# A change to a kernel

A Trainium2 kernel in raw Bass. Each change is traced through the code before it is run; then its result is given, and at the end why.

## The inputs

From the reference program:

~~~python
D_MODEL = 2048
BATCH = 1
SEQ = 256
DEPTH = 1
N_HEADS = 16
QK_NOPE_DIM = 128
QK_ROPE_DIM = 64
V_HEAD_DIM = 128
Q_LORA_RANK = 768
KV_LORA_RANK = 512
CONV_CHANNELS = D_MODEL
CONV_WIDTH = 31
CONV_PAD = CONV_WIDTH // 2
D_FF = 5632
ROPE_THETA = 10000.0
NORM_EPS = 1e-6
Q_BLOCK = 128
POS_OFFSET_MAX = 1024
COLS_CONV = 2 * CONV_CHANNELS
COLS_QDOWN = Q_LORA_RANK
COLS_KVDOWN = KV_LORA_RANK
COLS_KROPE = QK_ROPE_DIM
COLS_GATE_CONV = D_MODEL
COLS_GATE_MLA = D_MODEL
IN_COLS = COLS_CONV + COLS_QDOWN + COLS_KVDOWN + COLS_KROPE + COLS_GATE_CONV + COLS_GATE_MLA
IN_SPLITS = list(np.cumsum([COLS_CONV, COLS_QDOWN, COLS_KVDOWN, COLS_KROPE, COLS_GATE_CONV]).tolist())
kernel_name = "hybrid_conformer_mla_gated_encoder"
~~~

The reference program's inputs, by name, type and shape:

~~~text
x: float32 [1, 256, 2048]
positions: int32 [1, 256]
ffn1_norm_g: float32 [1, 2048]
ffn1_w_gate: float32 [1, 2048, 5632]
ffn1_w_up: float32 [1, 2048, 5632]
ffn1_w_down: float32 [1, 5632, 2048]
mix_norm_g: float32 [1, 2048]
w_in: float32 [1, 2048, 9536]
conv_w_dw: float32 [1, 31, 2048]
conv_b_dw: float32 [1, 2048]
conv_ln_g: float32 [1, 2048]
conv_ln_b: float32 [1, 2048]
conv_w_pw_out: float32 [1, 2048, 2048]
mla_q_norm_g: float32 [1, 768]
mla_w_uq: float32 [1, 768, 3072]
mla_kv_norm_g: float32 [1, 512]
mla_w_ukv: float32 [1, 512, 4096]
mla_w_o: float32 [1, 2048, 2048]
w_out: float32 [1, 2048, 2048]
ffn2_norm_g: float32 [1, 2048]
ffn2_w_gate: float32 [1, 2048, 5632]
ffn2_w_up: float32 [1, 2048, 5632]
ffn2_w_down: float32 [1, 5632, 2048]
final_norm_g: float32 [2048]
~~~

## The kernel

This version passes the check below. Parts that the changes do not touch are left out, as marked.

~~~python
from contextlib import ExitStack
import numpy as np
import concourse.bass as bass
from concourse import mybir
F32 = mybir.dt.float32
F32R = mybir.dt.float32r
I32 = mybir.dt.int32
ALU = mybir.AluOpType
ACT = mybir.ActivationFunctionType
AX = mybir.AxisListType
P = 128
T = 256
D = 2048
KT = D // P
D_FF = 5632
FT = D_FF // P
N_HEADS = 16
PAIRS = N_HEADS // 2
ROPE = 64
KV_RANK = 512
Q_RANK = 768
KVT = KV_RANK // P
QT = Q_RANK // P
TAPS = 31
PAD = TAPS // 2
HEAD_DIM = P + ROPE
SOFTMAX_SCALE = float(HEAD_DIM) ** -0.5
EPS = 1e-6
WIDE = 512
DEEP = 2
SLOTS = 4
UNIT = WIDE * DEEP
AHEAD = SLOTS
HALVED = 3
ROUNDER = 1.5 * 2.0 ** 23
PI_BELOW = 3.1415925
TWO_PI_PARTS = (6.25, 17.0 / 512.0, -1.7821788787841797e-05, 3.968374073792802e-09)
class Group:
    def __init__(self, kind, stage, i, width, deep, u0):
        self.kind, self.stage, self.i, self.width, self.deep, self.u0 = kind, stage, i, width, deep, u0
        self.n = deep // DEEP
        self.last = u0 + self.n - 1
        self.pair = 0
        self.act_before = 0
        self.dve_before = 0
        self.turn = 0
        self.turns = 0
class Turn:
    def __init__(self, hi_before, lo_before, hi, lo):
        self.hi_before, self.lo_before, self.hi, self.lo = hi_before, lo_before, hi, lo
ON_ACT = ("gate", "glu_gate", "sig_conv", "sig_mla")
TURNS = {"up": (2, 1, 1), "resid": (2, 2, 2), "glu": (2, 1, 0), "kv": (2, 2, 2), "q1": (2, 2, 2),
         "qrope": (2, 1, 1), "merge": (2, 1, 1)}
TURN_AFTER = {"kv": 4, "q1": 5}
LATE_TURN_AFTER = 11
class Plan:
    def __init__(self):
        self.groups, self.turns, self.units = [], [], []
# ... lines 59 to 123 left out
    def more_turns(self, n, hi, lo):
        first = len(self.turns)
        for _ in range(n):
            self.turns.append(Turn(self.his, self.los, hi, lo))
            self.his += hi
            self.los += lo
        return first
    def stage(self, name):
        return [g for g in self.groups if g.stage == name]
    def at(self, name):
        return self.stage(name)[0].u0
def encoder(nc, streams, xt_in, x_in, pos_in, gains_in, final_in, taps_in, const_in, freq_in, out):
    plan = Plan()
    groups, turns, units = plan.groups, plan.turns, plan.units
    n_units = len(units)
    H0 = plan.heads
    M0 = plan.at("mla_out")
    with ExitStack() as ctx:
        def sb(name, shape, dt=F32, stack=ctx):
            return stack.enter_context(nc.sbuf_tensor(name, shape, dt))
        def sem(name):
            return ctx.enter_context(nc.semaphore(name))
# ... lines 146 to 162 left out
        taps = sb("taps", [P, KT, TAPS + 1])
# ... lines 164 to 190 left out
        active = prod[:, :, :].rearrange("p a (b t) -> p (a b) t", b=2)
        sb("before_hidden", [P, 256])
        outs = ExitStack()
        hidden = sb("hidden", [P, FT, 2, T], F32R, outs)
        final_gain = sb("final_gain", [P, D], F32, outs)
        outs.close()
        outs = ExitStack()
        x0_squares = sb("x0_squares", [P, 2, D], F32, outs)
        sb("before_xt", [P, FT * 2 * T - KT * T - 2 * D], F32, outs)
        xt = sb("xt", [P, KT, T], F32, outs)
        outs.close()
        padded = sb("padded", [P, KT, T + 2 * PAD])
        conv = padded[:, :, PAD:PAD + T]
        sb("before_attn", [P, 32])
        outs = ExitStack()
        attn = sb("attn", [P, KT, 2, T], F32R, outs)
        outs.close()
        outs = ExitStack()
        scratch = sb("scratch", [P, PAIRS, 4, T], F32, outs)
        outs.close()
        conv_acc = scratch[:, 4:8, 1, :]
        conv_prod = (scratch[:, 4:8, 2, :], scratch[:, 4:8, 3, :])
        merged = sb("merged", [P, KT, 2, T], F32R)
        sig_conv = sb("sig_conv", [P, 2, D])
        outs = ExitStack()
        cq_raw = sb("cq_raw", [P, 2, Q_RANK], F32, outs)
        kr = sb("kr", [P, 2, ROPE], F32, outs)
        kr_cos = sb("kr_cos", [P, 2, ROPE], F32, outs)
        kr_sin = sb("kr_sin", [P, 2, ROPE], F32, outs)
        k_rot = sb("k_rot", [P, 2, 2, ROPE], F32, outs)
        outs.close()
        sig_mla = sb("sig_mla", [P, 2, D])
        outs = ExitStack()
        ln_squares = sb("ln_squares", [P, KT, T], F32, outs)
        ln_mean = sb("ln_mean", [P, T], F32, outs)
        ln_var = sb("ln_var", [P, T], F32, outs)
        ln_root = sb("ln_root", [P, T], F32, outs)
        ln_rstd = sb("ln_rstd", [P, T], F32, outs)
        outs.close()
        c_kv = sb("c_kv", [P, KVT, 2, T], F32R)
        c_q = sb("c_q", [P, QT, 2, T], F32R)
        k_rope = sb("k_rope", [P, 2, 2, T], F32R)
        value = sb("value", [P, 2, 2, 2 * P], F32R)
        averager = sb("averager", [P, P])
        gain = {}
        at = 0
        for name, n in (("ffn1", KT), ("mix", KT), ("ffn2", KT), ("ln_g", KT), ("ln_b", KT), ("q", QT), ("kv", KVT)):
            gain[name] = gains[:, at:at + n, :]
            at += n
        bank = [ctx.enter_context(nc.psum_tensor(f"bank{n}", [P, WIDE], F32)) for n in range(6)]
        turned_bank = [ctx.enter_context(nc.psum_tensor(f"turned{n}", [P, WIDE], F32)) for n in range(2)]
# ... lines 242 to 251 left out
        small_loaded = sem("small_loaded")
# ... lines 253 to 258 left out
        turned = sem("turned")
        turn_hi = sem("turn_hi")
        turn_lo = sem("turn_lo")
        x0_squared = sem("x0_squared")
        squared = sem("squared")
        var_ready = sem("var_ready")
        root_ready = sem("root_ready")
        factor_ready = sem("factor_ready")
        stat_step = sem("stat_step")
        scaled = sem("scaled")
        table_input = sem("table_input")
        table_loaded = sem("table_loaded")
        xt_hi = sem("xt_hi")
        xt_lo = sem("xt_lo")
        pos_float = sem("pos_float")
        angle_step = sem("angle_step")
        angle_ready = sem("angle_ready")
        trig_ready = sem("trig_ready")
        cleared = sem("cleared")
        tap_made = sem("tap_made")
        tap_done = sem("tap_done")
        key_step = sem("key_step")
        query_step = sem("query_step")
        q_hi = sem("q_hi")
        k_hi = sem("k_hi")
        v_hi = sem("v_hi")
        q_copied = sem("q_copied")
        k_copied = sem("k_copied")
        v_copied = sem("v_copied")
        scores_ready = sem("scores_ready")
        max_step = sem("max_step")
        max_ready = sem("max_ready")
        exp_ready = sem("exp_ready")
        inv_ready = sem("inv_ready")
        probs_ready = sem("probs_ready")
        value_summed = sem("value_summed")
        head_hi = sem("head_hi")
        head_lo = sem("head_lo")
        channels_summed = sem("channels_summed")
        centered = sem("centered")
        ln_squared = sem("ln_squared")
        ln_rooted = sem("ln_rooted")
        ln_scaled = sem("ln_scaled")
# ... lines 302 to 310 left out
        def banks(g):
            return bank[2 * g.pair], bank[2 * g.pair + 1]
        def columns_of(g):
            return slice(WIDE * g.i, WIDE * (g.i + 1))
        def freed(g):
            return (by_act, g.act_before + 2) if g.kind in ON_ACT else (by_dve, g.dve_before + 2)
        def turn_freed(n):
            t = turns[n]
            return (turn_lo, t.lo_before + t.lo) if t.lo else (turn_hi, t.hi_before + t.hi)
        STAT = {"x0": 1, "mix": 2, "kv": 3, "q": 4, "ffn2": 5, "final": 6}
        SQUARED = {"mix": 8, "kv": 10, "q": 12, "ffn2": 20, "final": 28}
        NEXT_STAT = {"ffn1_down": "mix", "w_out": "ffn2", "ffn2_down": "final"}
        FACTOR_OF = {"ffn1_up": "x0", "conv_in": "mix", "ffn2_up": "ffn2"}
        NEXT_GAIN = {"ffn1_down": "mix", "w_out": "ffn2"}
        FACTOR = {"ffn1_down": 0.5, "w_out": 1.0, "ffn2_down": 0.5}
        KV_END, Q_END = plan.stage("latents")[0].last, plan.stage("latents")[2].last
        MIX_END = plan.stage("ffn1_down")[-1].last
        FFN2_END = plan.stage("w_out")[-1].last
        D1 = plan.at("ffn1_down")
        TAIL = n_units - SLOTS
        HALF = D // 2
        BY_DVE = 1216
        X0_AT, OPEN_AT = 12, 16
        LN_SUMS, LN_CENTER, LN_DEVIATE, LN_SQUARES = M0 + 9, M0 + 15, M0 + 16, M0 + 18
        LN_VAR, LN_FACTOR, LN_SCALE, LN_OPEN = M0 + 24, M0 + 25, M0 + 26, M0 + 27
        MEAN_AT, VAR_AT = M0 + 10, M0 + 20
        CONV0, QR0 = plan.at("conv_in") + 22, plan.at("q_rope")
        SPARE, GATES = plan.stage("latents")[1].u0 + 4, plan.at("conv_gate") + 12
        N_TAPS = 4 * TAPS
        def taps_due(u):
            n = int(0.85 * max(0, min(u, SPARE) - CONV0) + 0.5 * max(0, min(u, GATES) - SPARE)
                    + max(0, min(u, QR0) - GATES)) + int(0.65 * max(0, u - H0 - 4))
            open_groups = sum(u >= g.last + 7 for g in plan.stage("conv_in") if g.kind == "glu")
            return min(n, TAPS * open_groups, N_TAPS)
        def by_scalar(t):
            return t % 3 != 1
        def taps_made(n):
            return 4 * sum(by_scalar(m % TAPS) for m in range(n + 1))
        def taps_done(n):
            return sum(0 if m % TAPS == 0 else 1 if by_scalar(m % TAPS) else 4 for m in range(n + 1))
        CONV_DONE = taps_done(N_TAPS - 1)
        block = ctx.enter_context(nc.Block())
        @block.sync
        def _(sp):
            def load(u):
                stage, at, n = units[u]
                if u >= SLOTS:
                    sp.wait_ge(lo_ready, u + 1 - SLOTS)
                sp.dma_start(raw[:, u % SLOTS, 0:n], streams[stage][at, :, 0:n]).then_inc(raw_loaded[u % SLOTS], 16)
            def load_xt(u):
                k = slice(DEEP * u, DEEP * (u + 1))
                sp.dma_start(xt[:, k, :], xt_in[:, k, :]).then_inc(xt_loaded[u], 16)
            def load_half(u, r):
                stage, at, n = units[u]
                cols = slice(r * WIDE, (r + 1) * WIDE)
                sp.dma_start(raw[:, u, cols], streams[stage][at, :, cols]).then_inc((first_loaded, raw_loaded)[r][u], 16)
            load_half(0, 0)
            sp.dma_start(xt[:, 0, :], xt_in[:, 0, :]).then_inc(xt_first, 16)
            sp.dma_start(gains[:, :, :], gains_in).then_inc(gains_loaded, 16)
            load_half(0, 1)
            sp.dma_start(xt[:, 1, :], xt_in[:, 1, :]).then_inc(xt_loaded[0], 16)
            for u in range(1, KT // DEEP):
                if u < HALVED:
                    load_half(u, 0)
                    load_xt(u)
                    load_half(u, 1)
                else:
                    load_xt(u)
                    load(u)
            sp.dma_start(identity[:, :], const_in).then_inc(small_loaded, 16)
            sp.dma_start(taps[:, :, :], taps_in).then_inc(small_loaded, 16)
            sp.dma_start(freq[:, :, :], freq_in).then_inc(small_loaded, 16)
            sp.dma_start(pos_i[:, :], pos_in).then_inc(small_loaded, 16)
            for u in range(KT // DEEP, n_units):
                if u == plan.at("ffn2_up") + 8:
                    sp.wait_ge(unit_used, plan.at("ffn2_up"))
                    sp.dma_start(final_gain[:, :], final_in).then_inc(final_loaded, 16)
                load(u)
                if X0_AT - 4 <= u < X0_AT:
                    cols = slice(WIDE * (u - X0_AT + 4), WIDE * (u - X0_AT + 5))
                    sp.dma_start(x[:, :, cols], x_in[:, :, cols]).then_inc(x_loaded, 16)
            sp.wait_ge(out_by_dve, 1)
            sp.dma_start(out[:, 0, 0:HALF], x[:, 0, 0:HALF]).then_inc(stored, 16)
            sp.wait_ge(out_by_act, 1)
            sp.dma_start(out[:, 0, HALF:D], x[:, 0, HALF:D]).then_inc(stored, 16)
            for n in range(2):
                cols = slice(BY_DVE // 2 * n, BY_DVE // 2 * (n + 1))
                sp.wait_ge(out_by_dve, n + 2)
                sp.dma_start(out[:, 1, cols], x[:, 1, cols]).then_inc(stored, 16)
            sp.wait_ge(stored, 80)
        @block.scalar
        def _(act):
            def round_unit(u):
                n = units[u][2]
                j = u % SLOTS
                act.wait_ge(raw_loaded[j], 16 * (u // SLOTS + 1))
                if u >= SLOTS:
                    act.wait_ge(unit_used, u + 1 - SLOTS)
                act.activation(w_hi[:, j, 0:n], raw[:, j, 0:n], ACT.Copy).then_inc(hi_ready, 1)
            def take_root(name):
                act.wait_ge(var_ready, STAT[name])
                act.activation(root[:, :], var[:, :], ACT.Sqrt).then_inc(root_ready, 1)
            def raise_x(k):
                act.activation(h[:, k, 0, :], xt[:, k, :], ACT.Copy, scale=gain["ffn1"][:, k, :]).then_inc(xt_hi, 1)
# ... lines 415 to 429 left out
            def square(src, dst, acc, kept=1):
                if squares[0] > kept:
                    act.wait_ge(squared, squares[0] - kept)
                squares[0] += 1
                act.activation(dst, src, ACT.Square, accum_out=acc).then_inc(squared, 1)
# ... lines 435 to 469 left out
            def take_turns(n):
                g = groups[n]
                for b in range(g.turns):
                    t = turned_bank[(g.turn + b) % 2]
                    act.wait_ge(turned, g.turn + b + 1)
                    pair = t[:, :].rearrange("p (b t) -> p b t", b=2)
                    k = 2 * b + (0 if g.kind in ("kv", "q1") else 4 * g.i)
                    if g.kind in ("up", "merge", "qrope"):
                        dst = {"up": hidden, "merge": merged, "qrope": q_rope}[g.kind]
                        act.activation(dst[:, k:k + 2, 0, :], pair, ACT.Copy).then_inc(turn_hi, 1)
                    elif g.kind in ("resid", "kv", "q1"):
                        dst, col = {"kv": (c_kv, "kv"), "q1": (c_q, "q"), "resid": (h, NEXT_GAIN.get(g.stage))}[g.kind]
                        for r in range(2):
                            act.activation(dst[:, k + r, 0, :], pair[:, r, :], ACT.Copy,
                                           scale=gain[col][:, k + r, :]).then_inc(turn_hi, 1)
                    elif g.kind == "glu":
                        act.activation(conv[:, k:k + 2, :], pair, ACT.Copy).then_inc(turn_hi, 1)
            def take_late_turns():
                act.wait_ge(turned, plan.q_turn + 1)
                for r in range(2):
                    act.activation(c_q[:, 4 + r, 0, :], turned_bank[plan.q_turn % 2][:, r * T:(r + 1) * T], ACT.Copy,
                                   scale=gain["q"][:, 4 + r, :]).then_inc(turn_hi, 1)
                t = turned_bank[plan.k_turn % 2]
                act.wait_ge(turned, plan.k_turn + 1)
                act.wait_ge(cleared, 4)
                for j in range(2):
                    rows = slice(ROPE * j, ROPE * (j + 1))
                    act.activation(k_rope[rows, j, 0, :], t[rows, 0:T], ACT.Copy).then_inc(turn_hi, 1)
            def make_tap(n):
                i, t = n // TAPS, n % TAPS
                if not by_scalar(t):
                    return
                if t == 0:
                    g = plan.stage("conv_in")[2 * i + 1]
                    act.wait_ge(turn_hi, turns[g.turn + 1].hi_before + 1)
                    act.wait_ge(cleared, 4)
                    if n:
                        act.wait_ge(tap_done, taps_done(n - 1))
                    for r in range(4):
                        m = 4 * i + r
                        act.activation(conv_acc[:, r, :], padded[:, m, 0:T], ACT.Identity, scale=taps[:, m, 0:1],
                                       bias=taps[:, m, TAPS:TAPS + 1]).then_inc(tap_made, 1)
                    return
                made = taps_made(n) // 4 - 1 - (i + 1)
# ... lines 514 to 516 left out
                for r in range(4):
                    m = 4 * i + r
                    act.activation(conv_prod[made % 2][:, r, :], padded[:, m, t:t + T], ACT.Copy,
                                   scale=taps[:, m, t:t + 1]).then_inc(tap_made, 1)
            def attend_exp(p):
                for j in range(2):
                    act.wait_ge(max_ready, 2 * p + j + 1)
                    for q in range(2):
                        act.activation(probs[:, j, q * T:(q + 1) * T], scores[j][:, q * T:(q + 1) * T], ACT.Exp,
                                       bias=row_max[:, j, q:q + 1], scale=SOFTMAX_SCALE,
                                       accum_out=row_sum[:, j, q:q + 1]).then_inc(exp_ready, 1)
            def attend_scale(p):
                for j in range(2):
                    act.wait_ge(inv_ready, 2 * p + j + 1)
                    for q in range(2):
                        cols = slice(q * T, (q + 1) * T)
                        act.activation(probs[:, j, cols], probs[:, j, cols], ACT.Copy,
                                       scale=row_inv[:, j, q:q + 1]).then_inc(probs_ready, 1)
            def attend_turn(p):
                for j in range(2):
                    n = plan.probs_turn + 2 * p + j
                    act.wait_ge(turned, n + 1)
                    act.activation(probs_t[:, j, :], turned_bank[n % 2][:, :], ACT.Copy).then_inc(turn_hi, 1)
            def attend_out(p):
                act.wait_ge(value_summed, p + 1)
                if p == 4:
                    act.wait_ge(tap_done, CONV_DONE)
                for j in range(2):
                    act.activation(attn[:, 2 * p + j, 0, :], out_bank[:, j * T:(j + 1) * T], ACT.Copy).then_inc(head_hi, 1)
            def keep_queries(s):
                act.wait_ge(unit_used, H0 + 4 * s + 2)
                if s:
                    act.wait_ge(scores_ready, 2 * s)
                act.activation(q_nope[:, :, 0, :], q_bank[:, :].rearrange("p (j t) -> p j t", j=2), ACT.Copy).then_inc(q_hi, 1)
            def keep_keys(s):
                act.wait_ge(unit_used, H0 + 4 * s + 3)
                if s:
                    act.wait_ge(scores_ready, 2 * s)
                act.activation(k_nope[:, :, 0, :], k_bank[:, :].rearrange("p (j t) -> p j t", j=2), ACT.Copy).then_inc(k_hi, 1)
            def keep_values(s):
                act.wait_ge(unit_used, H0 + 4 * s + 4)
                if s > 1:
                    act.wait_ge(value_summed, s - 1)
                act.activation(value[:, s % 2, :, :].rearrange("p k d -> p (k d)"), v_bank[:, :], ACT.Copy).then_inc(v_hi, 1)
            def keep_mean():
                act.wait_ge(turned, plan.mean_turn + 1)
                act.activation(ln_mean[:, :], turned_bank[plan.mean_turn % 2][:, 0:T], ACT.Copy).then_inc(turn_hi, 1)
            def deviate(i):
                act.wait_ge(centered, i + 1)
                act.activation(ln_squares[:, 4 * i:4 * i + 4, :], conv[:, 4 * i:4 * i + 4, :],
                               ACT.Square).then_inc(ln_squared, 1)
            def ln_take_root():
                t = turns[plan.var_turn]
                act.wait_ge(turn_lo, t.lo_before + t.lo)
                act.activation(ln_root[:, :], ln_var[:, :], ACT.Sqrt).then_inc(ln_rooted, 1)
            def open_channels(n):
                act.wait_ge(ln_scaled, n // 2 + 1)
                if n > 1:
                    act.wait_ge(ln_lo, n - 1)
                for r in range(2):
                    k = 2 * n + r
                    act.activation(active[:, k % 4, :], conv[:, k, :], ACT.Silu, scale=gain["ln_g"][:, k, :],
                                   bias=gain["ln_b"][:, k, :]).then_inc(ln_opened, 1)
            act.wait_ge(table_input, 1)
            act.activation(table[:, :], total[:, :], ACT.Copy).then_inc(table_loaded, 1)
            for u in range(n_units):
# ... lines 583 to 637 left out
                if u == n_units - SLOTS:
                    act.wait_ge(table_loaded, 1)
                    act.wait_ge(small_loaded, 64)
                    act.activation(table[:, :], identity[:, 0:2], ACT.Sqrt).then_inc(table_loaded, 1)
            g = groups[-1]
# ... lines 643 to 654 left out
        def _(pe):
            def multiply(dst, fixed, moving, first, last):
                fixed_hi, fixed_lo = fixed
                moving_hi, moving_lo = moving
                pe.matmul(dst, fixed_hi, moving_hi, start=first, stop=False)
                pe.matmul(dst, fixed_hi, moving_lo, start=False, stop=False)
                return pe.matmul(dst, fixed_lo, moving_hi, start=False, stop=last)
            def turn(n, src, first_column):
                if n > 1:
                    pe.wait_ge(*turn_freed(n - 2))
                for r in range(2):
                    for tt in range(2):
                        c = first_column + r * P
                        last = pe.transpose(turned_bank[n % 2][:, r * T + tt * P:r * T + (tt + 1) * P],
                                            src[:, tt, c:c + P], identity[:, :])
                last.then_inc(turned, 1)
            def turn_group(n):
                g = groups[n]
                if n == 1:
                    pe.wait_ge(small_loaded, 64)
                if g.kind in ("up", "glu", "resid"):
                    pe.wait_ge(by_dve, g.dve_before + 2)
# ... lines 677 to 688 left out
            def late_turns():
                pe.wait_ge(scaled, 4)
                turn(plan.q_turn, cq_raw, 4 * P)
                n = plan.k_turn
                pe.wait_ge(*turn_freed(n - 2))
                pe.wait_ge(key_step, 7)
                for tt in range(2):
                    last = pe.transpose(turned_bank[n % 2][:, tt * P:(tt + 1) * P],
                                        k_rot[:, tt, :, :].rearrange("p d c -> p (d c)"), identity[:, :])
                last.then_inc(turned, 1)
            def low_turned(stage, kinds, k):
                g = [g for g in plan.stage(stage) if g.kind in kinds][k // 4]
                t = turns[g.turn + k % 4 // 2]
                return t.lo_before + t.lo
            STATIONARY = {"ffn1_up": h, "ffn1_down": hidden, "conv_in": h, "latents": h, "conv_gate": h,
# ... lines 704 to 754 left out
            def open_tile(u, r, k, dst, hi, lo):
                a, b = slice(0, P), slice(P, T)
                pe.wait_ge(*((first_hi, u + 1), (hi_ready, u + 1))[r])
                pe.wait_ge(xt_hi, k + 1)
                pe.matmul(dst[0][:, :], h[:, k, 0, a], hi, start=k == 0, stop=False)
                pe.matmul(dst[1][:, :], h[:, k, 0, b], hi, start=k == 0, stop=False)
                pe.wait_ge(*((first_lo, u + 1), (lo_ready, u + 1))[r])
                pe.matmul(dst[0][:, :], h[:, k, 0, a], lo, start=False, stop=False)
                pe.matmul(dst[1][:, :], h[:, k, 0, b], lo, start=False, stop=False)
                pe.wait_ge(xt_lo, k + 1)
                pe.matmul(dst[0][:, :], h[:, k, 1, a], hi, start=False, stop=False)
                return pe.matmul(dst[1][:, :], h[:, k, 1, b], hi, start=False, stop=False)
            def last_units():
                g = groups[-1]
                for tt in range(2):
                    tokens = slice(tt * P, (tt + 1) * P)
                    for u in range(TAIL, n_units):
                        if tt == 0:
                            pe.wait_ge(lo_ready, u + 1)
                        for r in range(DEEP):
                            k = DEEP * (u - g.u0) + r
                            cols = slice(r * WIDE, (r + 1) * WIDE)
                            last = multiply(banks(g)[tt][:, :], (hidden[:, k, 0, tokens], hidden[:, k, 1, tokens]),
                                            (w_hi[:, u % SLOTS, cols], w_lo[:, u % SLOTS, cols]), False, k == g.deep - 1)
                        if tt == 1:
                            last.then_inc(unit_used, 1)
                    if tt == 0:
                        last.then_inc(first_tile_done, 1)
            def attend_scores(p):
                pe.wait_ge(q_copied, p + 1)
                pe.wait_ge(k_copied, p + 1)
                g = plan.stage("q_rope")[p // 4]
                pe.wait_ge(turn_lo, turns[g.turn + p % 4 // 2].lo_before + 1)
                if p:
                    pe.wait_ge(exp_ready, 4 * p)
# ... lines 790 to 800 left out
            def attend_turn(p):
                for j in range(2):
                    n = plan.probs_turn + 2 * p + j
                    pe.wait_ge(*turn_freed(n - 2))
                    pe.wait_ge(probs_ready, 4 * p + 2 * j + 2)
                    for q in range(2):
                        for k in range(2):
                            last = pe.transpose(turned_bank[n % 2][:, k * T + q * P:k * T + (q + 1) * P],
                                                probs[:, j, q * T + k * P:q * T + (k + 1) * P], identity[:, :])
                    last.then_inc(turned, 1)
# ... lines 811 to 826 left out
            def block_of(u, k):
                cols = slice(k * P, (k + 1) * P)
                return w_hi[:, u % SLOTS, cols], w_lo[:, u % SLOTS, cols]
            def head_pair(s):
                u = H0 + 4 * s
                if s:
                    attend_scores(s - 1)
                pe.wait_ge(q_copied, s) if s else pe.wait_ge(*freed(groups[plan.first_mla - 2]))
                for j in range(2):
                    pe.wait_ge(lo_ready, u + j + 1)
# ... lines 837 to 844 left out
                pe.wait_ge(lo_ready, u + 3)
                pe.wait_ge(k_copied, s) if s else pe.wait_ge(*freed(groups[plan.first_mla - 2]))
                for j in range(2):
                    for k in range(KVT):
# ... lines 849 to 851 left out
                pe.wait_ge(lo_ready, u + 4)
                pe.wait_ge(v_copied, s) if s else pe.wait_ge(*freed(groups[plan.first_mla - 1]))
                slot = (u + 3) % SLOTS
                for tt in range(2):
# ... lines 856 to 863 left out
            def turn_after(u):
                if u in plan.turn_at:
                    turn_group(plan.turn_at[u])
            def average(t, summed):
                pe.wait_ge(cleared, 5)
                pe.wait_ge(channels_summed, summed)
                pe.wait_ge(*turn_freed(t - 2))
                pe.matmul(turned_bank[t % 2][:, 0:T], averager[:, :], row_sums[:, 0, :], start=True,
                          stop=True).then_inc(turned, 1)
            u = 0
            while u < TAIL:
                if H0 <= u < M0:
                    head_pair((u - H0) // 4)
                    u += 4
                    continue
                if u == M0:
                    attend_scores(PAIRS - 1)
                if u in plan.starts:
                    wait_banks(plan.starts[u])
                    g = groups[plan.starts[u]]
                wide_unit(u, g)
                turn_after(u)
                if u == Q_END + LATE_TURN_AFTER:
                    late_turns()
                if u == M0:
                    attend_values(PAIRS - 2)
                if u == M0 + 3:
                    attend_turn(PAIRS - 1)
                if u == M0 + 4:
                    attend_values(PAIRS - 1)
                if u == MEAN_AT:
                    average(plan.mean_turn, 5)
                if u == VAR_AT:
                    average(plan.var_turn, 10)
                u += 1
            last_units()
        @block.vector
        def _(dve):
            st = [0]
            def linked(ins):
                st[0] += 1
                ins.then_inc(stat_step, 1)
                dve.wait_ge(stat_step, st[0])
            def split_unit(u):
                n, j = units[u][2], u % SLOTS
                dve.wait_ge(hi_ready, u + 1)
                dve.tensor_tensor(w_lo[:, j, 0:n], raw[:, j, 0:n], w_hi[:, j, 0:n], ALU.subtract).then_inc(lo_ready, 1)
            def lower_x(k):
                dve.wait_ge(xt_hi, k + 1)
                dve.scalar_tensor_tensor(out=h[:, k, 1, :], in0=xt[:, k, :], scalar=gain["ffn1"][:, k, :],
                                         in1=h[:, k, 0, :], op0=ALU.mult, op1=ALU.subtract).then_inc(xt_lo, 1)
            def open_unit(u):
                dve.wait_ge(first_hi, u + 1)
                dve.tensor_tensor(w_lo[:, u, 0:WIDE], raw[:, u, 0:WIDE], w_hi[:, u, 0:WIDE], ALU.subtract).then_inc(first_lo, 1)
                lower_x(DEEP * u)
                dve.wait_ge(hi_ready, u + 1)
                dve.tensor_tensor(w_lo[:, u, WIDE:UNIT], raw[:, u, WIDE:UNIT], w_hi[:, u, WIDE:UNIT],
                                  ALU.subtract).then_inc(lo_ready, 1)
                lower_x(DEEP * u + 1)
            def variance(name, parts, dim):
                stat = STAT[name]
                if name == "x0":
                    dve.wait_ge(x0_squared, 2)
                else:
                    dve.wait_ge(squared, SQUARED[name])
                src = sums[:, stat, :, 0]
                if parts > 1:
                    linked(dve.tensor_reduce(total[:, :], sums[:, stat, :, 0:parts], AX.X, ALU.add))
                    src = total[:, :]
                dve.tensor_scalar(var[:, :], src, 1.0 / dim, EPS, ALU.mult, ALU.add).then_inc(var_ready, 1)
            def factor(name, dst):
                n = STAT[name]
                dve.wait_ge(var_ready, n)
                dve.wait_ge(root_ready, n)
                linked(dve.reciprocal(dst[:, :], root[:, :]))
                linked(dve.tensor_tensor(root[:, :], dst[:, :], dst[:, :], ALU.mult))
                linked(dve.tensor_tensor(root[:, :], root[:, :], var[:, :], ALU.mult))
                linked(dve.tensor_scalar(root[:, :], root[:, :], -0.5, 1.5, ALU.mult, ALU.add))
                dve.tensor_tensor(dst[:, :], dst[:, :], root[:, :], ALU.mult).then_inc(factor_ready, 1)
                dve.wait_ge(factor_ready, n)
            prod_turns = [0]
            def prod_free(g):
                if prod_turns[0]:
                    dve.wait_ge(turned, prod_turns[0])
                prod_turns[0] = g.turn + g.turns
# ... lines 949 to 996 left out
            def rotate_queries(g, b):
                def heads_of(ap):
                    return ap.rearrange("p (n c) -> p n c", c=ROPE)
                half = ROPE // 2
                prod_free(g)
                for tt in range(2):
# ... lines 1003 to 1006 left out
                    dve.tensor_tensor(sines[:, :, 0:half], src[:, :, half:ROPE],
                                      sin[:, None, 0:half].to_broadcast((P, 8, half)), ALU.mult).then_inc(query_step, 1)
                    dve.tensor_tensor(sines[:, :, half:ROPE], src[:, :, 0:half],
                                      sin[:, None, half:ROPE].to_broadcast((P, 8, half)), ALU.mult).then_inc(by_dve, 1)
                for tt in range(2):
                    dve.wait_ge(query_step, 6 * g.i + 4)
                    dve.wait_ge(by_dve, g.dve_before + tt + 1)
                    dve.tensor_tensor(prod[:, tt, :], prod[:, tt, :], opened[:, tt, :], ALU.add).then_inc(query_step, 1)
            def rotate_keys():
                half = ROPE // 2
                dve.wait_ge(trig_ready, 1)
                dve.wait_ge(key_step, 2)
                dve.tensor_tensor(kr_cos[:, :, :], kr[:, :, :], trig[:, :, 1, :], ALU.mult).then_inc(key_step, 1)
                dve.tensor_tensor(kr_sin[:, :, 0:half], kr[:, :, half:ROPE], trig[:, :, 0, 0:half],
                                  ALU.mult).then_inc(key_step, 1)
                dve.tensor_tensor(kr_sin[:, :, half:ROPE], kr[:, :, 0:half], trig[:, :, 0, half:ROPE],
                                  ALU.mult).then_inc(key_step, 1)
                dve.wait_ge(key_step, 5)
                for d in range(2):
                    dve.tensor_tensor(k_rot[:, :, d, :], kr_cos[:, :, :], kr_sin[:, :, :], ALU.add).then_inc(key_step, 1)
            def take_turns(n):
                g = groups[n]
                for b in range(g.turns):
# ... lines 1030 to 1034 left out
                    if g.kind in ("up", "merge", "qrope"):
                        dst = {"up": hidden, "merge": merged, "qrope": q_rope}[g.kind]
                        dve.wait_ge(turn_hi, t.hi_before + 1)
                        dve.tensor_tensor(dst[:, k:k + 2, 1, :], pair, dst[:, k:k + 2, 0, :],
                                          ALU.subtract).then_inc(turn_lo, 1)
                    else:
                        dst, col = {"kv": (c_kv, "kv"), "q1": (c_q, "q"), "resid": (h, NEXT_GAIN.get(g.stage))}[g.kind]
                        dve.wait_ge(turn_hi, t.hi_before + t.hi)
                        for r in range(2):
                            dve.scalar_tensor_tensor(out=dst[:, k + r, 1, :], in0=pair[:, r, :], scalar=gain[col][:, k + r, :],
                                                     in1=dst[:, k + r, 0, :], op0=ALU.mult,
                                                     op1=ALU.subtract).then_inc(turn_lo, 1)
            def take_late_turns():
                dve.wait_ge(turn_hi, turns[plan.q_turn].hi_before + 2)
                for r in range(2):
                    dve.scalar_tensor_tensor(out=c_q[:, 4 + r, 1, :], in0=turned_bank[plan.q_turn % 2][:, r * T:(r + 1) * T],
                                             scalar=gain["q"][:, 4 + r, :], in1=c_q[:, 4 + r, 0, :], op0=ALU.mult,
                                             op1=ALU.subtract).then_inc(turn_lo, 1)
                dve.wait_ge(turn_hi, turns[plan.k_turn].hi_before + 2)
                for j in range(2):
                    rows = slice(ROPE * j, ROPE * (j + 1))
                    dve.tensor_tensor(k_rope[rows, j, 1, :], turned_bank[plan.k_turn % 2][rows, 0:T], k_rope[rows, j, 0, :],
                                      ALU.subtract).then_inc(turn_lo, 1)
            def clear_once():
                dve.memset(padded[:, :, 0:PAD], 0.0).then_inc(cleared, 1)
                dve.memset(padded[:, :, PAD + T:T + 2 * PAD], 0.0).then_inc(cleared, 1)
                dve.memset(k_rope[ROPE:P, 0, :, :].bitcast(F32), 0.0).then_inc(cleared, 1)
                dve.memset(k_rope[0:ROPE, 1, :, :].bitcast(F32), 0.0).then_inc(cleared, 1)
                dve.memset(averager[:, :], 1.0 / D).then_inc(cleared, 1)
            def laps_of_angles():
                dve.wait_ge(small_loaded, 64)
                dve.wait_ge(turned, plan.stage("ffn1_up")[-1].turn + 2)
                dve.tensor_copy(pos_f[:, :], pos_i[:, :]).then_inc(pos_float, 1)
                dve.wait_ge(pos_float, 1)
# ... lines 1069 to 1077 left out
            def reduced_angles():
                src = angle
                for c in TWO_PI_PARTS:
                    linked(dve.scalar_tensor_tensor(out=trig[:, :, :, :], in0=laps[:, :, :, :], scalar=-c,
                                                    in1=src[:, :, :, :], op0=ALU.mult, op1=ALU.add))
                    src = trig
                linked(dve.tensor_scalar(trig[:, :, 1, :], trig[:, :, 1, :], 0.5 * np.pi, None, ALU.add))
                dve.tensor_scalar(trig[:, :, :, :], trig[:, :, :, :], -PI_BELOW, PI_BELOW, ALU.max,
                                  ALU.min).then_inc(angle_ready, 1)
            def take_tap(n):
                i, t = n // TAPS, n % TAPS
# ... lines 1089 to 1103 left out
            def attend_max(p):
                for j in range(2):
                    dve.wait_ge(scores_ready, 2 * p + j + 1)
                    dve.tensor_reduce(row_inv[:, j, :], scores[j][:, :].rearrange("p (q k) -> p q k", q=2), AX.X,
                                      ALU.max).then_inc(max_step, 1)
                    dve.wait_ge(max_step, 2 * p + j + 1)
                    dve.tensor_scalar(row_max[:, j, :], row_inv[:, j, :], -SOFTMAX_SCALE, None,
                                      ALU.mult).then_inc(max_ready, 1)
            def attend_inv(p):
                for j in range(2):
                    dve.wait_ge(exp_ready, 4 * p + 2 * j + 2)
                    dve.reciprocal(row_inv[:, j, :], row_sum[:, j, :]).then_inc(inv_ready, 1)
            def keep_queries(s):
                dve.wait_ge(q_hi, s + 1)
                dve.tensor_tensor(q_nope[:, :, 1, :], q_bank[:, :].rearrange("p (j t) -> p j t", j=2), q_nope[:, :, 0, :],
                                  ALU.subtract).then_inc(q_copied, 1)
            def keep_keys(s):
                dve.wait_ge(k_hi, s + 1)
                dve.tensor_tensor(k_nope[:, :, 1, :], k_bank[:, :].rearrange("p (j t) -> p j t", j=2), k_nope[:, :, 0, :],
                                  ALU.subtract).then_inc(k_copied, 1)
            def keep_values(s):
                dve.wait_ge(v_hi, s + 1)
                hi, lo = (v[:, s % 2, :, :].rearrange("p k d -> p (k d)") for v in (value, value_lo))
                dve.tensor_tensor(lo, v_bank[:, :], hi, ALU.subtract).then_inc(v_copied, 1)
            def attend_turn(p):
                for j in range(2):
                    n = plan.probs_turn + 2 * p + j
                    dve.wait_ge(turn_hi, turns[n].hi_before + 1)
                    dve.tensor_tensor(probs_lo[:, j, :], turned_bank[n % 2][:, :], probs_t[:, j, :],
                                      ALU.subtract).then_inc(turn_lo, 1)
            def split_heads(p):
                dve.wait_ge(head_hi, 2 * p + 2)
                for j in range(2):
                    dve.tensor_tensor(attn[:, 2 * p + j, 1, :], out_bank[:, j * T:(j + 1) * T], attn[:, 2 * p + j, 0, :],
                                      ALU.subtract).then_inc(head_lo, 1)
            adds = [0]
            def add_channels(a, b, dst):
                if adds[0]:
                    dve.wait_ge(channels_summed, adds[0])
                adds[0] += 1
                dve.tensor_tensor(dst, a, b, ALU.add).then_inc(channels_summed, 1)
            def sum_channels(src, i):
                if i == 0:
                    add_channels(src[:, 0:4, :], src[:, 4:8, :], row_sums)
                elif i < 3:
                    add_channels(row_sums, src[:, 4 * i + 4:4 * i + 8, :], row_sums)
                else:
                    add_channels(row_sums[:, 0:2, :], row_sums[:, 2:4, :], row_sums[:, 0:2, :])
                    add_channels(row_sums[:, 0, :], row_sums[:, 1, :], row_sums[:, 0, :])
            def center(i):
                part = conv[:, 4 * i:4 * i + 4, :]
                dve.tensor_tensor(part, part, ln_mean[:, None, :].to_broadcast((P, 4, T)), ALU.subtract).then_inc(centered, 1)
            def ln_variance():
                dve.wait_ge(turned, plan.var_turn + 1)
                dve.tensor_scalar(ln_var[:, :], turned_bank[plan.var_turn % 2][:, 0:T], EPS, None,
                                  ALU.add).then_inc(turn_lo, 1)
            def ln_factor():
                dve.wait_ge(ln_rooted, 1)
                linked(dve.reciprocal(ln_rstd[:, :], ln_root[:, :]))
                linked(dve.tensor_tensor(ln_root[:, :], ln_rstd[:, :], ln_rstd[:, :], ALU.mult))
                linked(dve.scalar_tensor_tensor(out=ln_root[:, :], in0=ln_root[:, :], scalar=-0.5, in1=ln_var[:, :],
                                                op0=ALU.mult, op1=ALU.mult))
                linked(dve.scalar_tensor_tensor(out=ln_rstd[:, :], in0=ln_root[:, :], scalar=1.5, in1=ln_rstd[:, :],
                                                op0=ALU.add, op1=ALU.mult))
            def scale_channels(i):
                part = conv[:, 4 * i:4 * i + 4, :]
                dve.tensor_tensor(part, part, ln_rstd[:, None, :].to_broadcast((P, 4, T)), ALU.mult).then_inc(ln_scaled, 1)
            def split_channels(n):
                dve.wait_ge(ln_opened, 2 * n + 2)
                two = active[:, 2 * (n % 2):2 * (n % 2) + 2, :]
                dve.tensor_scalar(h[:, 2 * n:2 * n + 2, 0, :], two, 1.0, None, ALU.mult).then_inc(ln_hi, 1)
                dve.wait_ge(ln_hi, n + 1)
                dve.tensor_tensor(h[:, 2 * n:2 * n + 2, 1, :], two, h[:, 2 * n:2 * n + 2, 0, :],
                                  ALU.subtract).then_inc(ln_lo, 1)
            dve.memset(total[:, :], 0.0).then_inc(table_input, 1)
            dve.wait_ge(gains_loaded, 16)
            for u in range(n_units):
# ... lines 1181 to 1218 left out
                if u == KV_END + AHEAD + 1:
                    for tt in range(2):
                        dve.tensor_scalar(prod[:, tt, :], prod[:, tt, :], rstd_kv[:, tt:tt + 1], None,
                                          ALU.mult).then_inc(scaled, 1)
                if u == Q_END + AHEAD:
                    rotate_keys()
                if u == Q_END + AHEAD + 1:
                    for tt in range(2):
                        dve.tensor_scalar(cq_raw[:, tt, :], cq_raw[:, tt, :], rstd_q[:, tt:tt + 1], None,
                                          ALU.mult).then_inc(scaled, 1)
                for n in range(taps_due(u - 1), taps_due(u)):
                    take_tap(n)
                if part == 0 and 1 <= s <= PAIRS:
                    attend_inv(s - 1)
                if (s == PAIRS + 1 and part == 0) or (2 <= s <= PAIRS and part == 1):
                    split_heads(s - 2)
                if part == 3 and 1 <= s <= PAIRS:
                    attend_turn(s - 1)
                if LN_SUMS <= u < LN_SUMS + 4:
                    if u == LN_SUMS:
                        dve.wait_ge(tap_done, CONV_DONE)
                        dve.wait_ge(head_hi, N_HEADS)
                    sum_channels(conv, u - LN_SUMS)
                if LN_CENTER <= u < LN_CENTER + 4:
                    if u == LN_CENTER:
                        dve.wait_ge(turn_hi, turns[plan.mean_turn].hi_before + 1)
                    center(u - LN_CENTER)
                if LN_SQUARES <= u < LN_SQUARES + 4:
                    dve.wait_ge(ln_squared, min(u - LN_SQUARES + 2, 4))
                    sum_channels(ln_squares, u - LN_SQUARES)
                if u == LN_VAR:
                    ln_variance()
                if u == LN_FACTOR:
                    ln_factor()
                    dve.wait_ge(centered, 4)
                if LN_SCALE <= u < LN_SCALE + 4:
                    scale_channels(u - LN_SCALE)
                if LN_OPEN <= u < LN_OPEN + 8:
                    split_channels(u - LN_OPEN)
                for g in plan.stage("ffn2_down")[:3]:
                    if u == g.last + 8:
                        dve.wait_ge(final_loaded, 16)
                        dve.wait_ge(squared, SQUARED["ffn2"] + 2 * (g.i + 1))
# ... lines 1262 to 1289 left out
def units_of(w):
    k, width = w.shape
    return w.reshape(k // (DEEP * P), DEEP, P, width).transpose(0, 2, 1, 3).reshape(-1, P, DEEP * width)
def column_groups(*weights):
    cuts = range(0, weights[0].shape[1], WIDE)
    return np.concatenate([units_of(w[:, c:c + WIDE]) for c in cuts for w in weights], 0)
def padded_to(units, n):
    out = np.zeros(units.shape[:2] + (n,), units.dtype)
    out[:, :, :units.shape[2]] = units
    return out
def head_units(w_uq, w_ukv):
    q = w_uq.reshape(QT, P, PAIRS, 2, HEAD_DIM)[..., :P]
    kv = w_ukv.reshape(KVT, P, PAIRS, 2, 2 * P)
    out = np.zeros((PAIRS, 4, P, 2 * KVT * P), w_uq.dtype)
    for j in range(2):
        out[:, j, :, :QT * P] = q[:, :, :, j, :].transpose(2, 1, 0, 3).reshape(PAIRS, P, QT * P)
    out[:, 2] = kv[..., :P].transpose(2, 1, 3, 0, 4).reshape(PAIRS, P, 2 * KVT * P)
    out[:, 3] = kv[..., P:].transpose(2, 1, 0, 3, 4).reshape(PAIRS, P, 2 * KVT * P)
    return out.reshape(-1, P, 2 * KVT * P)
def columns(v):
    return v.reshape(-1, P).T[:, :, None]
def kernel(**inputs):
# ... lines 1312 to 1324 left out
        "conv_in": column_groups(conv_g, conv_a),
# ... lines 1326 to 1345 left out
    arrays["final_in"] = np.tile(a["final_norm_g"].reshape(1, D), (P, 1))
# ... lines 1347 to 1353 left out
    arrays["freq_in"] = np.tile(rows[None], (P, 1, 1))
    nc = _bacc.Bacc("TRN2", target_bir_lowering=False, num_devices=1, dynamic_dma_scratch_size=1024)
    handles, feeds = {}, {}
    for name, array in arrays.items():
        array = np.ascontiguousarray(array)
        feeds[f"in_{name}"] = array
        handles[name] = nc.dram_tensor(f"in_{name}", array.shape, mybir.dt.from_np(array.dtype),
                                       kind="ExternalInput").ap()
    out = nc.dram_tensor("out", (P, 2, D), F32, kind="ExternalOutput").ap()
# ... lines 1363 to 1368 left out
~~~

## The check

Each version is built for the chip and then run in the instruction-level simulator with its race detector on. The run must end, and the outputs must be finite and agree with the reference within bounds. A version can fail by a data race, a semaphore race, a deadlock, NaN or inf, wrong values, a read of memory that it has not written, or a refusal by the build. The simulator fills memory that was never written with NaN and refuses most reads of bytes that still belong to an earlier tile. The race detector takes semaphore waits and drains, with what follows from them, as order. Queue order serves between TensorE's matmuls and transposes, except in the row-tile case below; on another engine it does not order a compute instruction's write after an earlier compute instruction's read, whatever the distance. It also counts as data races, when nothing orders them, two engines on one PSUM bank and 32-partition quadrant, reads included; two matmuls from different row tiles of one tiling mode into one bank and quadrant; and two Pool instructions in which different Q7 cores both read or both write the same 16 partitions, the cores being counted from each operand's start partition. A wait on an engine's compute instruction covers its earlier compute instructions. Most reads of SBUF or PSUM bytes last written under another tensor's name are refused, padding included.

## Change 1, to the kernel above

~~~diff
--- before.py
+++ after.py
@@ -209,6 +209,7 @@
         scratch = sb("scratch", [P, PAIRS, 4, T], F32, outs)
         outs.close()
         conv_acc = scratch[:, 4:8, 1, :]
+        pool_acc = scratch[:, 4:8, 0, :]
         conv_prod = (scratch[:, 4:8, 2, :], scratch[:, 4:8, 3, :])
         merged = sb("merged", [P, KT, 2, T], F32R)
         sig_conv = sb("sig_conv", [P, 2, D])
@@ -277,6 +278,7 @@
         cleared = sem("cleared")
         tap_made = sem("tap_made")
         tap_done = sem("tap_done")
+        pool_tap = sem("pool_tap")
         key_step = sem("key_step")
         query_step = sem("query_step")
         q_hi = sem("q_hi")
@@ -336,10 +338,11 @@
         MEAN_AT, VAR_AT = M0 + 10, M0 + 20
         CONV0, QR0 = plan.at("conv_in") + 22, plan.at("q_rope")
         SPARE, GATES = plan.stage("latents")[1].u0 + 4, plan.at("conv_gate") + 12
-        N_TAPS = 4 * TAPS
+        N_TAPS = 3 * TAPS
+        POOL_DONE = 4 * TAPS + 1
         def taps_due(u):
-            n = int(0.85 * max(0, min(u, SPARE) - CONV0) + 0.5 * max(0, min(u, GATES) - SPARE)
-                    + max(0, min(u, QR0) - GATES)) + int(0.65 * max(0, u - H0 - 4))
+            n = int(0.72 * max(0, min(u, SPARE) - CONV0) + 0.4 * max(0, min(u, GATES) - SPARE)
+                    + 0.87 * max(0, min(u, QR0) - GATES))
             open_groups = sum(u >= g.last + 7 for g in plan.stage("conv_in") if g.kind == "glu")
             return min(n, TAPS * open_groups, N_TAPS)
         def by_scalar(t):
@@ -541,6 +544,7 @@
                 act.wait_ge(value_summed, p + 1)
                 if p == 4:
                     act.wait_ge(tap_done, CONV_DONE)
+                    act.wait_ge(pool_tap, POOL_DONE)
                 for j in range(2):
                     act.activation(attn[:, 2 * p + j, 0, :], out_bank[:, j * T:(j + 1) * T], ACT.Copy).then_inc(head_hi, 1)
             def keep_queries(s):
@@ -897,6 +901,25 @@
                     average(plan.var_turn, 10)
                 u += 1
             last_units()
+        @block.gpsimd
+        def _(pool):
+            g = plan.stage("conv_in")[7]
+            pool.wait_ge(small_loaded, 64)
+            pool.wait_ge(cleared, 2)
+            pool.wait_ge(turn_hi, turns[g.turn + 1].hi_before + 1)
+            for t in range(TAPS):
+                if t:
+                    pool.wait_ge(pool_tap, 4 * t)
+                for r in range(4):
+                    m = 12 + r
+                    if t == 0:
+                        pool.tensor_scalar(pool_acc[:, r, :], padded[:, m, 0:T], taps[:, m, 0:1], taps[:, m, TAPS:TAPS + 1],
+                                           ALU.mult, ALU.add).then_inc(pool_tap, 1)
+                    else:
+                        pool.scalar_tensor_tensor(out=pool_acc[:, r, :], in0=padded[:, m, t:t + T], scalar=taps[:, m, t:t + 1],
+                                                  in1=pool_acc[:, r, :], op0=ALU.mult, op1=ALU.add).then_inc(pool_tap, 1)
+            pool.wait_ge(pool_tap, 4 * TAPS)
+            pool.tensor_copy(conv[:, 12:16, :], pool_acc).then_inc(pool_tap, 1)
         @block.vector
         def _(dve):
             st = [0]
@@ -1237,6 +1260,7 @@
                 if LN_SUMS <= u < LN_SUMS + 4:
                     if u == LN_SUMS:
                         dve.wait_ge(tap_done, CONV_DONE)
+                        dve.wait_ge(pool_tap, POOL_DONE)
                         dve.wait_ge(head_hi, N_HEADS)
                     sum_channels(conv, u - LN_SUMS)
                 if LN_CENTER <= u < LN_CENTER + 4:
~~~

### Trace

1. The hunks in order.
 - `pool_acc = scratch[:, 4:8, 0, :]` is a new view of `scratch`, shape [128, 4, 256] F32. It adds no allocation.
 - `pool_tap` is a new semaphore.
 - `N_TAPS` goes from 124 to 93, `POOL_DONE = 4 * TAPS + 1` is 125, and `taps_due` gets new rates and loses its term after `H0`.
 - `attend_out(4)` on ScalarE gains a wait for `pool_tap` at 125.
 - A new Pool program does the 31 taps of channel tiles 12 to 15.
 - The vector program at `LN_SUMS` gains a wait for `pool_tap` at 125.

2. Which bytes does `pool_acc` share? `attn`, `scratch` and `merged` are each 32768 bytes per partition. The first two are closed before the next is opened, so all three start at one address. `scratch[:, p]` is 4 x 256 floats, the span of `attn` heads 2p and 2p+1. Thus `pool_acc` covers the hi halves of heads 8, 10, 12 and 14. `conv_acc` uses index 1 and `conv_prod` indices 2 and 3, so index 0 is disjoint from them.

3. Which earlier data lies there? `hidden` starts where `padded` starts: `padded` takes 18304 bytes and `before_attn` 128, so `scratch` begins at 18432 and its pair 4 at 34816. `hidden` reaches 45056, and `xt` covers 28672 to 45056, so the first feed-forward's `hidden` and `xt` lie under `pool_acc`. Pool's first write follows `pool.wait_ge(turn_hi, turns[g.turn + 1].hi_before + 1)`. That ScalarE increment follows `act.wait_ge(turned, ...)` for a transpose that TensorE issues after the `ffn1_down` products. The Trainium skill's TensorE page has matmuls starting and completing in program order, so the old reads of `hidden` are finished; `xt` was consumed before that.

4. Who writes those bytes next? `attend_out(4)` writes `attn[:, 8, 0, :]` and is preceded by `act.wait_ge(pool_tap, POOL_DONE)`. Pairs 0 to 3 write heads 0 to 7, which lie below `scratch` pair 4. VectorE's low halves wait on `head_hi`, and `merged` is written by ScalarE later in its program. The second feed-forward's `hidden` comes later again. The Pool wait in `attend_out` closes the reuse.

5. Pool input rows. `plan.stage("conv_in")[7]` matches `[2 * i + 1]` in `make_tap` with i = 3. The "glu" turns write `conv[:, k:k + 2, :]` with k = 2b + 4i, that is 12 and 14. Two turns with hi = 1 each end at `turns[g.turn + 1].hi_before + 1`, the value awaited. Rows 12 to 15 are therefore complete.

6. Edges and taps. At t = 0 the window is columns 0:256; at t = 15, 15:271; at t = 30, 30:286, and 286 is the row's length. The edges come from the first two memsets in `clear_once`, which raise `cleared` to 1 and 2; Pool waits for 2. The remaining memsets touch `k_rope` and `averager`, so 2 suffices. Four DMAs add 16 each to `small_loaded`, so 64 includes `taps`. All of these are read under the names they were written in.

7. Accumulation by hand. At t = 0 four instructions write `pool_acc[:, 0..3]` as x * tap + bias and raise `pool_tap` to 4. At t = 1 the wait is 4. At t = 15 the wait is 60, exactly what was issued before. At t = 30 the wait is 120, then the count becomes 124. Could a different set meet a wait? Only Pool increments it, and at each wait exactly that many have been issued, so all are needed. The read-modify-write of `pool_acc[:, r, :]` is ordered each trip.

8. The final copy writes `conv[:, 12:16, :]`, which the taps had been reading. `pool.wait_ge(pool_tap, 4 * TAPS)` stands before it, so this write after read has a wait. The copy raises the count to 125, equal to `POOL_DONE`.

9. Readers of the result. `sum_channels(conv, ...)` at `LN_SUMS` is behind `dve.wait_ge(pool_tap, POOL_DONE)`. `center(3)` rewrites rows 12:16 later on the same engine after that wait. ScalarE's `deviate` waits on `centered`. The other convolution groups use rows 0 to 11.

10. Does `taps_due` still reach 93? If not, `CONV_DONE` never arrives and ScalarE stops at `attend_out(4)`. The constructor of the plan is left out, so the unit layout is derived from widths. Let `conv_in` start at C: 4096 columns give 8 groups of 8 units, 64 units. Three latent groups of 8 follow, then four gate groups of 8 for each of the two gates. So `CONV0` = C+22, `SPARE` = C+76, `GATES` = C+100, `QR0` = C+152. The sum is 0.72*54 + 0.4*24 + 0.87*52 = 38.88 + 9.6 + 45.24 = 93.72, which truncates to 93. This equals `N_TAPS`, with a margin of 0.72. The exact fit supports the derived layout.

11. Does slower pacing upset the two-engine tap pipeline? Group i opens at C+16i+22. Tap 31 is due near C+66, long after group 1 opens at C+38. Tap 62 is due after `GATES`, long after group 2 opens at C+54. So no ScalarE wait on its own `turn_hi` precedes the increment. `taps_made`, `taps_done` and `CONV_DONE` are recomputed from n, and 93 = 3 * 31 ends on a whole group. Some lines of `make_tap` and nearly all of `take_tap` are left out, as are the loops calling `make_tap`; the printed lines show no constant tied to four groups other than `N_TAPS`.

12. Can the new waits make a cycle? Pool needs `small_loaded`, `cleared` and a `turn_hi` that all precede attention. After that it depends only on itself. Hence `attend_out(4)` and `LN_SUMS` wait on progress that needs neither of them.

13. Operands on Pool. All are F32 in SBUF, no PSUM, with 128 partitions from start 0. The two pointer scalars are one dtype. The GPSIMD page of the Trainium skill says core k serves its own 16 partitions and that consecutive Pool instructions are no barrier between cores; here every core stays on its own partitions, and the dependences carry waits anyway. For `scalar_tensor_tensor` on Pool specifically, the Trainium skill does not say whether the build takes it; this remains the one open point. The port shared with VectorE costs time, not order.

14. Values. `conv_acc` begins as padded * tap 0 + bias in column `TAPS`; Pool does the same with `ALU.mult, ALU.add`. Later trips use the tap at t and add. All arithmetic is fp32, with the same sum up to rounding.

15. Weighing. No fault was found. The riskiest access is the reuse of `pool_acc` bytes by `attn`, closed by `act.wait_ge(pool_tap, POOL_DONE)`; next is the tap count, which closes at 93.72 truncated to 93. What remains is acceptance of the Pool instruction and the hidden tap lines. The version is expected to pass.

Verdict before the run: it passes the check (chance of passing: 84 in 100).

### Result

The version was refused by the build.

~~~text
ValueError: I-17283: Engine Pool is invalid for TensorScalarPtr instruction. Must be DVE. A scalar_tensor_tensor runs only on the Vector engine (DVE), and the compiler refuses the program. Use nc.vector.scalar_tensor_tensor
  line 1387, in kernel: encoder(nc, {n: handles[n] for n in names}, handles["xt_in"], handles["x_in"], handles["pos_in"],
  line 904, in encoder: @block.gpsimd
  line 919, in _: pool.scalar_tensor_tensor(out=pool_acc[:, r, :], in0=padded[:, m, t:t + T], scalar=taps[:, m, t:t + 1],
~~~

## Trying a fix

Step 13 left open whether Pool may take `scalar_tensor_tensor`; the message answers at line 919: not on Pool, "Must be DVE". The t = 0 `pool.tensor_scalar` was already accepted. Later taps need product and add separately, with private product bytes and new `pool_tap` counts.

~~~diff
--- before.py
+++ after.py
@@ -212,4 +212,7 @@
         pool_acc = scratch[:, 4:8, 0, :]
         conv_prod = (scratch[:, 4:8, 2, :], scratch[:, 4:8, 3, :])
+        outs = ExitStack()
+        pool_prod = sb("pool_prod", [P, 4, T], F32, outs)
+        outs.close()
         merged = sb("merged", [P, KT, 2, T], F32R)
         sig_conv = sb("sig_conv", [P, 2, D])
@@ -340,5 +343,5 @@
         SPARE, GATES = plan.stage("latents")[1].u0 + 4, plan.at("conv_gate") + 12
         N_TAPS = 3 * TAPS
-        POOL_DONE = 4 * TAPS + 1
+        POOL_DONE = 5 * TAPS
         def taps_due(u):
             n = int(0.72 * max(0, min(u, SPARE) - CONV0) + 0.4 * max(0, min(u, GATES) - SPARE)
@@ -910,5 +913,5 @@
             for t in range(TAPS):
                 if t:
-                    pool.wait_ge(pool_tap, 4 * t)
+                    pool.wait_ge(pool_tap, 5 * t - 1)
                 for r in range(4):
                     m = 12 + r
@@ -917,7 +920,10 @@
                                            ALU.mult, ALU.add).then_inc(pool_tap, 1)
                     else:
-                        pool.scalar_tensor_tensor(out=pool_acc[:, r, :], in0=padded[:, m, t:t + T], scalar=taps[:, m, t:t + 1],
-                                                  in1=pool_acc[:, r, :], op0=ALU.mult, op1=ALU.add).then_inc(pool_tap, 1)
-            pool.wait_ge(pool_tap, 4 * TAPS)
+                        pool.tensor_scalar(pool_prod[:, r, :], padded[:, m, t:t + T], taps[:, m, t:t + 1], None,
+                                           ALU.mult).then_inc(pool_tap, 1)
+                if t:
+                    pool.wait_ge(pool_tap, 5 * t + 3)
+                    pool.tensor_tensor(pool_acc, pool_acc, pool_prod[:, :, :], ALU.add).then_inc(pool_tap, 1)
+            pool.wait_ge(pool_tap, POOL_DONE - 1)
             pool.tensor_copy(conv[:, 12:16, :], pool_acc).then_inc(pool_tap, 1)
         @block.vector
~~~

Tap 0 leaves count 4; each later tap adds four products and one sum, reaching 154, and the copy makes 155 = `POOL_DONE`. Every reuse has a wait. `pool_prod` lies under the start of `merged`, after the first `hidden` is finished and before ScalarE passes `attend_out(4)` towards the merge turns; it needs no space. The risks are a left-out early use of `merged`, and faults in the reduced tap schedule that the refusal hid. Chance of passing: 80 in 100.

The patched version failed with a data race.

~~~text
RaceCondition: Single-core race (core 0)
WRITE(attn) without proper synchronization with prior op READ(pool_prod) which is Pool instruction #159, but this WRITE is only synchronized with Pool instructions through #4.
Prior Instruction I-17491 :  PL TensorTensor wait:S[pool_tap]>=153 out=[dt.float32@scratch_set+4096:[[8192, 128], [1024, 4], [1, 256]]] in=[dt.float32@scratch_set+4096:[[8192, 128], [1024, 4], [1, 256]], dt.float32@pool_prod_set:[[1024, 128], [1, 1024]]] op=AluOpType.add  update:S[pool_tap]++1
Current Instruction I-3686 : ACT Activation wait:S[value_summed]>=1 out=[dt.float32r@attn_set:[[8192, 128], [1, 256]]] in=[dt.float32@bank3_set:[[512, 128], [1, 256]], 0, 1, 0] func=ActivationFunctionType.Copy  update:S[head_hi]++1
~~~

### A second try, on top of the first

The build now takes the Pool instructions, so the first cause held, but its patch placed `pool_prod` wrongly. The forecast took `merged` to lie apart from attention; step 2 had all of `attn`, `scratch` and `merged` at one address, so `pool_prod` covers heads 0 and 1. The ScalarE write waits for `value_summed` >= 1, hence `attend_out(0)`. The Pool `TensorTensor` waits for `pool_tap` >= 153 = 5 * 30 + 3: the sum of tap 30. Only `p == 4` waits for `POOL_DONE`, so nothing orders heads 0 and 1 after that read. One repair is bytes reused late and a wait before that reuse. `scratch[:, 3, :, :]` has the needed shape, lies under heads 6 and 7 and is outside the other taps' pairs 4 to 7. The Pool wait then belongs at `p == 3`.

~~~diff
--- before.py
+++ after.py
@@ -212,7 +212,5 @@
         pool_acc = scratch[:, 4:8, 0, :]
         conv_prod = (scratch[:, 4:8, 2, :], scratch[:, 4:8, 3, :])
-        outs = ExitStack()
-        pool_prod = sb("pool_prod", [P, 4, T], F32, outs)
-        outs.close()
+        pool_prod = scratch[:, 3, :, :]
         merged = sb("merged", [P, KT, 2, T], F32R)
         sig_conv = sb("sig_conv", [P, 2, D])
@@ -546,7 +544,8 @@
             def attend_out(p):
                 act.wait_ge(value_summed, p + 1)
+                if p == 3:
+                    act.wait_ge(pool_tap, POOL_DONE)
                 if p == 4:
                     act.wait_ge(tap_done, CONV_DONE)
-                    act.wait_ge(pool_tap, POOL_DONE)
                 for j in range(2):
                     act.activation(attn[:, 2 * p + j, 0, :], out_bank[:, j * T:(j + 1) * T], ACT.Copy).then_inc(head_hi, 1)
~~~

Heads 0 to 5 end where pair 3 begins. Heads 6 and 7 now follow count 155, and that same ScalarE wait covers heads 8 to 15, the later `merged` writes and, through `head_hi`, VectorE's low halves. Pool waits for nothing in attention, so the earlier wait closes no cycle. Before Pool starts, pair 3 holds only the finished first `hidden`, as `pool_acc` does. The tap schedule in left-out lines remains the risk. Chance of passing: 86 in 100.

The patched version passed the check.

The run confirms the last patch: the program builds and the race on heads 0 and 1 is gone, in the simulator, as the patched version was not run on a chip. It cures the fault, but it also orders Pool's final copy before `attend_out(3)`, which the race does not call for; a wait for 154 there, the last read of `pool_prod`, with 155 left at `p == 4`, is untried. The reduced tap schedule rests partly on lines left out, and for those only the run speaks.

## Why change 1 failed

The rule that decides the refusal comes from the build's message: a `scalar_tensor_tensor` may be issued on the Vector engine alone. Before the change all printed calls, such as those in `lower_x` and `ln_factor`, were on `dve`, and the taps of channel tiles 12 to 15 ran on ScalarE and VectorE.

The first try brought in a second fault; the change itself did not hide it. A tensor opened after an `ExitStack` is closed takes the closed tensor's bytes, so the last use of a scratch area there must be ordered before the next write to the bytes it shares. Before the change the tap buffers kept to `scratch` pairs 4 to 7, which `attn` takes over from `attend_out(4)` on, behind its wait for `CONV_DONE`. Pairs 0 to 3 had no tap data and needed no such wait.

On a chip. The build refuses this version, so no program exists and nothing reaches a chip.

The trace in hindsight. Step 13 reached the deciding line and called it "the one open point". Step 15 then let an unanswered legality question count towards a pass, with 84 as the chance. Dtype, memory and partitions were checked, but not which engine may run the instruction. The printed evidence leaned one way: every other printed `scalar_tensor_tensor` is issued on `dve`, and the Trainium skill's VectorE page names the instruction among those of the Vector engine. That was a warning, not a proof.

The finding of step 2, one start address for `attn`, `scratch` and `merged`, holds and decided the race of the first try. The `pool_tap` counts up to 125 and the 93.72 of step 10 recount correctly. Step 3 gives two false spans, counted from the start of `padded`. `hidden` is 44 x 2 x 256 floats, so it reaches 90112 and not 45056, and `xt` covers 73728 to 90112 and not 28672 to 45056. `pool_acc` lies between 34816 and 48128, so all of it is under `hidden` and none of it under `xt`. The wait on `turn_hi` covers the reads of `hidden`, so the finding does not change. The same holds for `pool_prod` in the patched version, at 30720 to 34816.

To carry over. When work moves from the Vector engine to Pool, check each instruction for being allowed on Pool, apart from its dtype and memory. A fused `scalar_tensor_tensor` is Vector only. Where the same question about another instruction stays unanswered, it should lower the forecast, not close as a pass. When splitting it needs a second buffer, list every tensor that shares the buffer's bytes and find the wait before the earliest next write.
